# A change to a kernel

A Trainium2 kernel in raw Bass. Each change is traced through the code before it is run; then its result is given, and at the end why.

## The inputs

From the reference program:

~~~python
D_MODEL = 1024
BATCH = 1
SEQ = 1024
DEPTH = 1
GRID_W = 64
CTX_LEN = 256
EPS = 1e-6
ROPE_THETA = 10000.0
Q_BLOCK = 128
BRANCH_WIDTH = D_MODEL // 2
N_BRANCH = 3
DA_HEADS = 4
DA_V_DIM = BRANCH_WIDTH // DA_HEADS
DA_QK_DIM = DA_V_DIM // 2
POOL_WINDOWS = (2, 4, 8, 16)
POOL_GROUPS = 4
POOL_GROUP = BRANCH_WIDTH // POOL_GROUPS
WA_HEAD_DIM = 64
WA_HEADS = BRANCH_WIDTH // WA_HEAD_DIM
WA_KV_HEADS = 2
WA_GROUP = WA_HEADS // WA_KV_HEADS
WA_WINDOW = 128
WA_BLOCK = 128
D_FF = ((8 * D_MODEL + 3 * 256 - 1) // (3 * 256)) * 256
IN_SPLITS = (
    DA_HEADS * 2 * DA_QK_DIM,
    DA_HEADS * 2 * DA_QK_DIM,
    DA_HEADS * DA_V_DIM,
    BRANCH_WIDTH,
    WA_HEADS * WA_HEAD_DIM,
    WA_KV_HEADS * WA_HEAD_DIM,
    WA_KV_HEADS * WA_HEAD_DIM,
    N_BRANCH * D_MODEL,
)
kernel_name = 'hybrid_diffattn_pool_swa_adaln_block'
_drawn_inputs = setup_inputs
def setup_inputs(seed: int = 0) -> dict:
    key = jax.random.key(seed)
    ks = jax.random.split(key, 17)
    def nrm(k, shape, s):
        return jax.random.normal(k, shape, jnp.float32) * s
    return {
        'x': nrm(ks[0], (BATCH, SEQ, D_MODEL), 1.0),
        'c': nrm(ks[1], (BATCH, D_MODEL), 1.0),
        'ctx': nrm(ks[2], (BATCH, CTX_LEN, D_MODEL), 1.0),
        'c_ctx': nrm(ks[3], (D_MODEL,), 1.0),
        'w_ada': nrm(ks[4], (DEPTH, D_MODEL, 6 * D_MODEL), 0.5 * D_MODEL ** -0.5),
        'b_ada': nrm(ks[5], (DEPTH, 6 * D_MODEL), 0.02),
        'norm_g': 1.0 + nrm(ks[6], (DEPTH, 4, D_MODEL), 0.02),
        'w_in': nrm(ks[7], (DEPTH, D_MODEL, IN_WIDTH), D_MODEL ** -0.5),
        'da_lambda': nrm(ks[8], (DEPTH, 4, DA_QK_DIM), 0.1),
        'da_subln_g': 1.0 + nrm(ks[9], (DEPTH, DA_V_DIM), 0.02),
        'pool_w': nrm(ks[10], (DEPTH, POOL_GROUPS, POOL_GROUP, POOL_GROUP), POOL_GROUP ** -0.5),
        'pool_scale': 1.0 + nrm(ks[11], (DEPTH, BRANCH_WIDTH), 0.02),
        'wa_sink': nrm(ks[12], (DEPTH, WA_HEADS), 0.5),
        'w_branch': nrm(ks[13], (DEPTH, N_BRANCH, BRANCH_WIDTH, D_MODEL), BRANCH_WIDTH ** -0.5),
        'w_out': nrm(ks[14], (DEPTH, D_MODEL, D_MODEL), D_MODEL ** -0.5),
        'w_ffn_in': nrm(ks[15], (DEPTH, D_MODEL, 2 * D_FF), D_MODEL ** -0.5),
        'w_ffn_out': nrm(ks[16], (DEPTH, D_FF, D_MODEL), D_FF ** -0.5),
    }
def setup_inputs(seed=0):
    import zlib
    import numpy as np
    out = dict(_drawn_inputs(seed))
    spreads = {}
    factors = {'norm_g': 4.145, 'da_lambda': 5.024, 'da_subln_g': 8.0, 'pool_scale': 8.0, 'wa_sink': 8.0}
    for name, (base, spread) in spreads.items():
        noise = np.random.default_rng([zlib.crc32(name.encode()), seed]).standard_normal(out[name].shape)
        drawn = base * np.exp(spread * noise) if base else spread * noise
        out[name] = jnp.asarray(drawn.astype(out[name].dtype))
    for name, factor in factors.items():
        out[name] = (out[name] * factor).astype(out[name].dtype)
    return out
~~~

## The kernel

This version passes the check below. Parts that the changes do not touch are left out, as marked.

~~~python
import math
from contextlib import ExitStack
import numpy as np
import concourse.bass as bass
from concourse import mybir
F32 = mybir.dt.float32
F32R = mybir.dt.float32r
BF16 = mybir.dt.bfloat16
ALU = mybir.AluOpType
ACT = mybir.ActivationFunctionType
AX = mybir.AxisListType
P = 128
D = 1024
SEQ = 1024
CTX = 256
TOK = SEQ + CTX
KC = D // P
TL = SEQ // P
TT = TOK // P
HALF = 512
# ... lines 21 to 24 left out
HD = 64
# ... lines 26 to 40 left out
KH = KC // 2
def parts_product(pe, out, stat, mov, first, last, onto=False):
    (sh, sl), (mh, ml) = stat, mov
    pe.matmul(out, sh, mh, start=first, stop=False, skip_group_check=onto)
    pe.matmul(out, sh, ml, start=False, stop=False, skip_group_check=onto)
    return pe.matmul(out, sl, mh, start=False, stop=last, skip_group_check=onto)
class Chain:
    def __init__(self, eng, sem, base=0):
        self.eng, self.sem, self.base, self.n = eng, sem, base, 0
    def did(self, ins):
        ins.then_inc(self.sem, 1)
        self.n += 1
    def settle(self):
        self.eng.wait_ge(self.sem, self.base + self.n)
    def link(self, ins):
        self.did(ins)
        self.settle()
def wide_product(pe, outs, stat, movs, first, last):
    sh, sl = stat
    for out, (mh, ml) in zip(outs, movs):
        pe.matmul(out, sh, mh, start=first, stop=False)
        pe.matmul(out, sh, ml, start=False, stop=False)
    for out, (mh, ml) in zip(outs, movs):
        mm = pe.matmul(out, sl, mh, start=False, stop=last)
# ... lines 65 to 70 left out
def mixer_in(nc, sem, banks, io, keep):
    h_hi, h_lo, ident, neg_lam, sub_g = (keep[n] for n in ("h_hi", "h_lo", "ident", "neg_lam", "sub_g"))
# ... lines 73 to 78 left out
    PAIRS = "ggrgrururgrgr" + "g" * 7
    NP = len(PAIRS)
    order = {kind: [p for p in range(NP) if PAIRS[p] == kind] for kind in "gru"}
    before = lambda kinds, p: sum(PAIRS[i] in kinds for i in range(p))
    assert [len(order[k]) for k in "gru"] == [12, 6, 2]
    with ExitStack() as ctx:
# ... lines 85 to 88 left out
        xt = [over(4096 * c, f"xt{c}", [P, 4, D]) for c in range(2)]
        xt.append(xt[0])
        ada = [piece(room, 4096 + 1024 * j) for j in range(4)] + [over(4096 + 1024 * j, f"ada{j}", [P, KC, P])[:] for j in range(4)]
        k_set = lambda j, at: (over(at, f"kw_hi{j}", [P, KC, P], F32R), over(at + 1024, f"kw_lo{j}", [P, KC, P], F32R),
# ... lines 93 to 95 left out
        v_hi, v_lo = (over(5120 * j, n, [P, KC, 2 * VW], F32R) for j, n in enumerate(("v_hi", "v_lo")))
# ... lines 97 to 99 left out
        kw_hi, kw_lo, kw_raw = zip(*k_sets)
# ... lines 101 to 123 left out
        xr = [room[:, 2048 + 1024 * j:3072 + 1024 * j] for j in range(2)]
        x_hi = [room[:, 4096 + 1024 * j:5120 + 1024 * j].bitcast(F32R) for j in range(2)]
        cos, sin = room[:, 6144:7168], room[:, 7168:8192]
        SWAP = [d ^ 1 for d in range(32)]
        LATE = [14, 15, 16, 17]
        late_w = [piece(room, at) for at in (0, 1024, 6144, 7168)]
        late_acc = room[:, 2048:4096]
        late_in, late_used, late_out = [sem(f"pr_late{j}") for j in range(4)], sem("pr_late_used"), sem("pr_late_out")
        cond, econd, silu = sb("cond", [P, 2, KC]), sb("econd", [P, 2, KC]), sb("silu", [P, KC, 2])
        ada_b, norm_g = sb("ada_b", [P, 48]), sb("norm_g", [P, 4, KC])
# ... lines 134 to 136 left out
        rows = spare[0:2, 512:1024].rearrange("p (a n) -> p a n", a=2)
        row_bank = lambda k: banks[(6, 7, 2, 3)[k % 4]]
# ... lines 139 to 144 stand in the diff
        turned, full_ready, hi_ready, dve = sem("in_turned"), sem("in_full"), sem("in_hi"), sem("in_dve")
        lo_ready = [sem(f"in_lo{j}") for j in range(2)]
# ... lines 147 to 150 left out
        kh_ready, kl_ready, kc_done, kc_hi, kc_lo = (sem(f"in_{n}") for n in ("kh", "kl", "kc_done", "kc_hi", "kc_lo"))
        kc_out = [sem(f"in_kc_out{j}") for j in range(2)]
        kq_done, kq_copied = sem("in_kq_done"), sem("in_kq_copied")
        t1_sum, t3_sum, t2_sum, t4_sum = (sem(f"in_{n}_sum") for n in ("t1", "t3", "t2", "t4"))
# ... lines 155 to 158 left out
        c11, c12, c21, c22, sigmoids = sem("pr_c11"), sem("pr_c12"), sem("pr_c21"), sem("pr_c22"), sem("pr_sig")
        ost_out, rope_out = [sem(f"pr_ost_out{j}") for j in range(2)], [sem(f"pr_rope_out{j}") for j in range(2)]
        table_in, rot_ready, rx_ready, rx_hi, rx_lo = (sem(f"pr_{n}") for n in ("table", "rot", "rx", "rx_hi", "rx_lo"))
# ... lines 162 to 172 left out
        def parted(p):
            return tiles_of(p)[:1] + (tiles_of(p - 1)[1:] if p else [])
        def place(rt):
            if rt == 0:
                return 12
            n, j = divmod(rt - 1, 2)
            return n + 4 * j if n < 4 else 8 + 2 * (n - 4) + j
# ... lines 180 to 196 stand in the diff
            sp.dma_start(xt[1][:], xv[:, 4:8, :]).then_inc(x_in[1], 16)
            sp.wait_ge(turned, 8)
            sp.dma_start(xt[2][:, 0:2, :], cv).then_inc(x_in[2], 16)
# ... lines 200 to 203 left out
            def load_k(j):
                src = io["w_kw"] if j == 4 else io["w_pairs"][j, 1]
                sp.dma_start(kw_raw[j][:], src).then_inc(kw_in[j], 16)
# ... lines 207 to 222 left out
                store_v(t)
            sp.wait_ge(v_done, TT)
# ... lines 225 to 235 stand in the diff
            sp.wait_ge(kq_done, 2)
            load_raw(1)
            def store_rope(rt, s):
                sp.wait_ge(rx_lo, rt + 1)
                sp.dma_start(io["qk"][place(rt), 0, :, 0:SEQ], x_hi[s].bitcast(F32)).then_inc(rope_out[s], 16)
                sp.dma_start(io["qk"][place(rt), 1, :, 0:SEQ], xr[s]).then_inc(rope_out[s], 16)
            for p in range(NP):
# ... lines 243 to 250 stand in the diff
                        sp.wait_ge(late_used, first)
                    else:
# ... lines 253 to 258 stand in the diff
                    sp.wait_ge(late_out, 16)
                    for j in range(2):
# ... lines 261 to 264 left out
                if PAIRS[p] != "r":
                    dst = io["gates"].rearrange("i m p n -> (i m) p n") if PAIRS[p] == "g" else io["u"]
                    first = 2 * before(PAIRS[p], p)
# ... lines 268 to 270 left out
                    sp.wait_ge(c12, p + 1)
                    sp.dma_start(dst[first], ost[:, 0:2, :].rearrange("p a n -> p (a n)")).then_inc(ost_out[0], 16)
# ... lines 273 to 275 left out
                    sp.wait_ge(c21, p + 1)
                    sp.dma_start(dst[first + 1], ost[:, 2:4, :].rearrange("p a n -> p (a n)")).then_inc(ost_out[1], 16)
            for j in range(2):
                sp.wait_ge(ost_out[j], 16 * before("gu", NP))
        @block.tensor
        def _(pe):
            def transposes(u):
                c, k = UN[u]
                pe.wait_ge(xn_ready, CH[c][-1] + 1)
                if u >= 2:
                    pe.wait_ge(full_ready, u - 1)
                for j in range(len(CH[c])):
                    mm = pe.transpose(banks[4 + u % 2][:, j * P:(j + 1) * P], xt[c][:, j, k * P:(k + 1) * P], ident[:])
                mm.then_inc(turned, 1)
            def turn_rows(k):
                pe.wait_ge(row_ready, k + 1)
# ... lines 292 to 302 stand in the diff
                                       start=(kk == 0), stop=(kk == KC - 1))
# ... lines 304 to 311 stand in the diff
                    pe.wait_ge(v_copied, 2 * (t - 1))
                tok = slice(t * P, (t + 1) * P)
# ... lines 314 to 327 left out
            for j in range(5):
# ... lines 329 to 331 left out
                if j == 4:
                    pe.wait_ge(kc_lo, 1)
                for k in range(KC):
                    mm = parts_product(pe, banks[4 + j % 4][:, 0:CTX], (kw_hi[j][:, k, :], kw_lo[j][:, k, :]),
# ... lines 336 to 345 stand in the diff
            ONTO = (3, 5, 6)
            for p in range(NP):
                for i in range(PRODUCTS):
# ... lines 349 to 351 left out
                    if p == 1 and i == 0:
                        pe.wait_ge(kc_lo, 5)
                        pe.wait_ge(kq_copied, 2)
                    if p >= 2 and i in (0, 1, 2, 4):
                        pe.wait_ge({0: c11, 1: c12, 2: c21, 4: u2_ready}[i], p - 1)
# ... lines 357 to 359 left out
                    for k in range(KH):
                        if p == 0 and i in (1, 2, 4, 6):
                            pe.wait_ge(cut_lo[{1: "T1", 2: "T3", 4: "T2", 6: "T4"}[i]], k + 1)
                        mm = parts_product(pe, out, (w_hi[i][:, k, :], w_lo[i][:, k, :]), at_k(MOVING[i], k),
# ... lines 364 to 368 left out
        SUMS = {1: 2, 2: 1, 4: 3, 5: 4}
        @block.scalar
# ... lines 371 to 378 stand in the diff
                act.wait_ge(mean_ready, c + 1)
                act.activation(rs[:, a:b], ss[:, a:b], ACT.Sqrt).then_inc(rs_ready, 1)
            def modulate(u):
# ... lines 382 to 390 left out
                dst = ctx_full[k % 4] if c == 2 else hf[c][:, k, :]
                act.activation(dst, banks[4 + u % 2][:, 0:w], ACT.Identity, scale=A[:, k, i:i + 1],
                               bias=shift[:, k, i:i + 1]).then_inc(full_ready, 1)
            def values(t):
# ... lines 395 to 397 left out
                for n in range(2):
                    act.activation(v_st[t % 2][:, n * VW:(n + 1) * VW], banks[2 * (t % 2) + n][:, 0:VW], ACT.Copy).then_inc(v_copied, 1)
            def k_weight_hi(j):
                act.wait_ge(kw_in[j], 16)
                act.activation(kw_hi[j][:], kw_raw[j][:], ACT.Copy).then_inc(kh_ready, 1)
            def moving_hi(name, b, src, k):
                act.activation(at_k(b, k)[0] if b is not T4 else b[0][k],
                               src[:, k, :] if b is not T4 else src[:, k, :].rearrange("p (a n) -> p a n", a=2),
                               ACT.Copy).then_inc(cut_hi[name], 1)
            def k_context(j):
                act.wait_ge(kc_done, j + 1)
                if j == 0:
                    for s in range(2):
                        act.wait_ge(v_out[s], 16 * TT // 2)
                if j >= 2:
                    act.wait_ge(kc_out[j % 2], 16 * (j // 2))
                act.activation(kc_st[j % 2][:, 0, :].bitcast(F32R), banks[4 + j % 4][:, 0:CTX], ACT.Copy).then_inc(kc_hi, 1)
# ... lines 415 to 422 stand in the diff
            statistics(0)
            for u in range(0, 8):
                modulate(u)
            for k in range(KC):
                if k % 2 == 0:
                    act.wait_ge(wv_in[k // 2], 16)
                act.activation(v_hi[:, k, :], v_raw[:, k, :], ACT.Copy).then_inc(vh_ready, 1)
# ... lines 430 to 455 left out
            def weight_hi(p, i):
# ... lines 457 to 464 left out
                act.activation(w_hi[i], source(p, i), ACT.Copy).then_inc(w_hi_ready, 1)
            k_context(0)
            k_weight_hi(4)
            k_context(1)
            act.wait_ge(kc_done, 2)
# ... lines 470 to 485 stand in the diff
            for k in range(KH):
                moving_hi("T4", T4, T4f, k)
# ... lines 488 to 495 left out
            def first_product(p):
# ... lines 497 to 502 left out
                act.activation(t1, banks[4 * (p % 2)], ACT.Copy).then_inc(t1_ready, 1)
            def second_product(p):
# ... lines 505 to 507 left out
                act.activation(z[:], banks[4 * (p % 2) + 2], ACT.Copy).then_inc(p5_ready, 1)
            def upper_left(p):
                act.wait_ge(acc_done, p * PRODUCTS + 4)
                if PAIRS[p] == "r":
                    act.wait_ge(rope_out[0], 32 * (before("r", p) + 1))
                    act.activation(xr[0][:, 0:HALF], banks[4 * (p % 2)], ACT.Copy).then_inc(c11, 1)
                else:
                    act.wait_ge(ost_out[0], 16 * before("gu", p))
                    act.activation(ost[:, 0, :], banks[4 * (p % 2)], ACT.Sigmoid if PAIRS[p] == "g" else ACT.Copy).then_inc(c11, 1)
            def gate(p, done, part):
                if PAIRS[p] == "g":
                    act.wait_ge(done, p + 1)
                    act.activation(ost[:, part, :], ost[:, part, :], ACT.Sigmoid).then_inc(sigmoids, 1)
            def rope_hi(rt, s):
                act.wait_ge(rx_ready, rt + 1)
                if rt == 0:
                    act.wait_ge(cut_lo["T3"], KH)
                act.activation(x_hi[s], xr[s], ACT.Copy).then_inc(rx_hi, 1)
# ... lines 526 to 531 stand in the diff
                second_product(p)
                for rt, j in parted(p):
                    if j:
                        rope_hi(rt, j)
# ... lines 536 to 540 left out
                if more:
                    weight_hi(p + 1, 3)
                    weight_hi(p + 1, 4)
# ... lines 544 to 553 stand in the diff
            src = ctx_full[k % 4] if c == 2 else hf[c][:, k, :]
            eng.wait_ge(hi_ready, u + 1)
            eng.tensor_tensor(h_lo[:, k, t0:t0 + w], src, h_hi[:, k, t0:t0 + w].bitcast(F32), ALU.subtract)\
               .then_inc(lo_ready[u % 2], 1)
        def moving_lo(eng, name, b, src, k):
            eng.wait_ge(cut_hi[name], k + 1)
            part = src[:, k, :].rearrange("p (a n) -> p a n", a=2) if b is T4 else src[:, k, :]
            eng.tensor_tensor(at_k(b, k)[1], part, at_k(b, k)[0].bitcast(F32), ALU.subtract).then_inc(cut_lo[name], 1)
        @block.gpsimd
        def _(pool):
# ... lines 564 to 566 left out
            def rope_cos(rt, s):
                if rt == 0:
                    pool.wait_ge(kq_copied, 2)
                    pool.wait_ge(table_in, 32)
                    pool.wait_ge(cut_lo["T2"], KH)
                else:
                    p = order["r"][(rt - 1) // 2]
                    pool.wait_ge(c21 if s else c11, p + 1)
                    pool.wait_ge(c22 if s else c12, p + 1)
                    pool.wait_ge(rx_ready, rt)
                pool.tensor_tensor(rot, xr[s], cos, ALU.mult).then_inc(rot_ready, 1)
# ... lines 578 to 584 left out
            pool.tensor_tensor(T3f, B22f, T3f, ALU.subtract).then_inc(t3_sum, 1)
# ... lines 586 to 593 left out
            for p in range(NP):
                more, roped = p + 1 < NP, tiles_of(p)
# ... lines 596 to 603 left out
        def _(v):
            ch = Chain(v, dve)
            def copy_rows(k):
                v.wait_ge(ada_used, 2 * k + 2)
                if k >= 2:
                    v.wait_ge(row_turned, k - 1)
                v.tensor_copy(rows[:, k % 2, :], row_bank(k)[0:2, 0:2 * P]).then_inc(row_ready, 1)
            def modulation(k):
                v.wait_ge(row_turned, k + 1)
                ps = row_bank(k)[:, 2 * P:2 * P + 4]
                v.tensor_scalar(shift[:, k, :], ps[:, 0:2], ada_b[:, k:k + 1], None, ALU.add).then_inc(ab_ready, 1)
                v.tensor_scalar(A[:, k, :], ps[:, 2:4], scale_b[:, k:k + 1], norm_g[:, 0, k:k + 1], ALU.add, ALU.mult)\
                 .then_inc(ab_ready, 1)
            def statistics(c):
                a, b = CH[c][0], CH[c][-1] + 1
                v.wait_ge(sq_done, b)
                v.tensor_scalar(ss[:, a:b], ss[:, a:b], 1.0 / D, EPS, ALU.mult, ALU.add).then_inc(mean_ready, 1)
                v.wait_ge(rs_ready, c + 1)
                ch.link(v.reciprocal(rs[:, a:b], rs[:, a:b]))
                for t in CH[c]:
                    v.tensor_scalar(xt[c][:, t - a, :], xt[c][:, t - a, :], rs[:, t:t + 1], None, ALU.mult).then_inc(xn_ready, 1)
            def unit(u):
                c, k = UN[u]
                w, t0 = len(CH[c]) * P, CH[c][0] * P
                src = ctx_full[k % 4] if c == 2 else hf[c][:, k, :]
                v.wait_ge(full_ready, u + 1)
                v.tensor_copy(h_hi[:, k, t0:t0 + w], src).then_inc(hi_ready, 1)
                if u % 2 == 0:
                    low_part(v, u)
            def k_weight_lo(j):
                v.wait_ge(kh_ready, j + 1)
                v.tensor_tensor(kw_lo[j][:], kw_raw[j][:], kw_hi[j][:].bitcast(F32), ALU.subtract).then_inc(kl_ready, 1)
            def k_context(j):
# ... lines 637 to 648 stand in the diff
                                             scale=1.0, scalar=0.0, op0=ALU.mult, op1=ALU.add,
                                             accum_out=lamd[:, i:i + 1])
            ins.then_inc(lam_dots, 1)
            v.wait_ge(lam_exp, 1)
# ... lines 653 to 665 stand in the diff
            statistics(1)
            for u in range(8, 16):
                unit(u)
# ... lines 669 to 671 left out
            for u in range(16, len(UN)):
                unit(u)
            def s13(p):
                left, right = raw[p % 2]
                v.wait_ge(raw_in[p % 2], 32 * (p // 2 + 1))
                if p:
                    v.wait_ge(w_lo_ready, p * PRODUCTS - 4)
                v.tensor_tensor(s3[:], left[:, 0:KH], right[:, 0:KH], ALU.subtract).then_inc(s_ready, 1)
                v.wait_ge(s_ready, p * 4 + 1)
                v.tensor_tensor(right[:, 0:KH], right[:, 0:KH], right[:, KH:KC], ALU.add).then_inc(s_ready, 1)
# ... lines 682 to 693 left out
            k_context(0)
            k_weight_lo(4)
# ... lines 696 to 711 stand in the diff
            for k in range(KH):
                moving_lo(v, "T2", T2, T1f, k)
# ... lines 714 to 717 left out
            def shared(p):
                v.wait_ge(acc_done, p * PRODUCTS + 5)
                v.wait_ge(t1_ready, p + 1)
                for done in (c22, c12, c21):
# ... lines 722 to 724 left out
            def target(p, row, half):
                if PAIRS[p] == "r":
                    v.wait_ge(rope_out[row], 32 * (before("r", p) + 1 - row))
                    return xr[row][:, half * HALF:(half + 1) * HALF]
# ... lines 729 to 737 left out
            def upper_right(p):
                v.wait_ge(acc_done, p * PRODUCTS + 6)
                v.tensor_tensor(target(p, 0, 1), u2, banks[4 * (p % 2) + 2], ALU.add).then_inc(c12, 1)
            def lower_left(p):
                v.wait_ge(acc_done, p * PRODUCTS + 7)
                v.tensor_tensor(target(p, 1, 0), u2, banks[4 * (p % 2) + 3], ALU.add).then_inc(c21, 1)
            def rope_swap(rt, s):
                if rt == 0:
                    v.wait_ge(kq_copied, 2)
                    v.wait_ge(table_in, 32)
                    v.wait_ge(cut_lo["T2"], KH)
                else:
                    p = order["r"][(rt - 1) // 2]
                    v.wait_ge(c21 if s else c11, p + 1)
                    v.wait_ge(c22 if s else c12, p + 1)
                    v.wait_ge(rx_ready, rt)
                ch.did(v.stream_shuffle(sw, xr[s], SWAP))
            def rope_sin():
                ch.settle()
                ch.did(v.tensor_tensor(sw, sw, sin, ALU.mult))
            def rope_sum(rt, s):
                ch.settle()
                v.wait_ge(rot_ready, rt + 1)
                v.tensor_tensor(xr[s], rot, sw, ALU.add).then_inc(rx_ready, 1)
# ... lines 762 to 794 stand in the diff
                        rope_lo(rt, j)
                if roped:
                    rope_sin()
                if more:
# ... lines 799 to 804 stand in the diff
                lower_right(p)
                if more:
                    s4(p + 1)
                if roped:
# ... lines 809 to 820 stand in the diff
    split = lambda tile, part: io["qk"][tile, part].rearrange("(s d) n -> d s n", d=HD)
    for part, a in ((0, 0), (1, HD)):
# ... lines 823 to 829 left out
def load_window_qk(io, sp, kv, buffers, landed):
    qs, k_st, k_sw = buffers
    k = io["qk"][12]
    for dst, a, part in ((k_st, 0, 0), (k_st, HD, 1), (k_sw, 0, 1), (k_sw, HD, 0)):
        for d0, s0, w in ((0, SEQ, CTX), (CTX, 0, SEQ)):
            sp.dma_start(dst[a:a + HD, d0:d0 + w].bitcast(F32), k[part, kv * HD:(kv + 1) * HD, s0:s0 + w]).then_inc(landed, 16)
    for n in range(2):
        for part, a in ((0, 0), (1, HD)):
            src = io["qk"][8 + 2 * kv + n, part].rearrange("(s d) n -> d s n", d=HD)
            sp.dma_start(qs[n][a:a + HD, :, 0:SEQ].bitcast(F32), src[:, :, 0:SEQ]).then_inc(landed, 16)
def diff(nc, sem, banks, io, keep):
    psum, ident, neg_lam, o, ss = keep["psum"], keep["ident"], keep["neg_lam"], keep["o"], keep["o_ss"]
# ... lines 842 to 844 left out
    with ExitStack() as ctx:
# ... lines 846 to 860 left out
        WW = SEQ + 2 * PAD
        G, PIECES, RING_P = len(POOL_WINDOWS), 2 * KC, 3
        upad, inv = sb("upad", [P, WW]), sb("inv", [P, SEQ])
        win = [sb(f"win{j}", [P, WW]) for j in range(2)]
        late_w = [sb(f"late_w{j}", [P, KC, P]) for j in range(RING_P)]
# ... lines 866 to 877 left out
        def slot(it, i, what):
            n = 3 * (i - LAG_TURN) + RING.index(what)
# ... lines 880 to 882 left out
        def _(sp):
            def load_piece(n):
                if n >= RING_P:
                    sp.wait_ge(piece_used, n - RING_P + 1)
                sp.dma_start(late_w[n % RING_P][:], io["w_ada"][2 * KC + n if n < KC else 4 * KC + n]).then_inc(piece_in[n % RING_P], 16)
# ... lines 888 to 910 left out
        def _(pool):
            ch = Chain(pool, pool_step)
            ch.did(pool.memset(upad[:, 0:PAD], 0.0))
            ch.link(pool.memset(upad[:, PAD + SEQ:], 0.0))
            for g, w in enumerate(POOL_WINDOWS):
                pool.wait_ge(u_in, 32 * (g + 1))
                src, width, step, i = upad, WW, 1, 0
                while step < w:
                    dst = win[i]
                    ch.link(pool.tensor_tensor(dst[:, 0:width - step], src[:, 0:width - step], src[:, step:width], ALU.add))
                    src, width, step, i = dst, width - step, 2 * step, 1 - i
                other = win[i]
                ch.link(pool.tensor_tensor(other[:, 0:SEQ], src[:, PAD - w // 2:PAD - w // 2 + SEQ], inv[:], ALU.mult))
# ... lines 924 to 927 left out
            silu_x = keep["silu_x"]
# ... lines 929 to 989 left out
        def _(act):
# ... lines 991 to 997 left out
            def copy_out(it, i, what):
# ... lines 999 to 1001 left out
                act.activation(at[t % 2][:, tiles[0]:tiles[-1] + 1, :],
                               banks[6 + b].rearrange("p (k n) -> p k n", n=P), ACT.Copy).then_inc(free[b], 1)
            def copy_last(it, i):
# ... lines 1005 to 1007 left out
                if t >= 1:
                    act.activation(o[:, bass.ds(it * TILES + (t - 1), 1), :].rearrange("p a n -> p (a n)"),
                                   banks[6 + b][:, 2 * P:3 * P], ACT.Copy, scale=rec[:, (t - 1) % 4, 0:1]).then_inc(o_ready, 1)
# ... lines 1011 to 1040 left out
        def _(v):
            def maximum(ch, it, i, s):
                v.wait_ge(sc_done[s], it * TILES + i + 1)
                ch.link(v.tensor_reduce(mx[:, s:s + 1], psum[:, 3 * s * HALF:3 * s * HALF + TOK], AX.X, ALU.max))
                v.tensor_scalar(neg_m[:, i % 2, s:s + 1], mx[:, s:s + 1], -SCALE, None, ALU.mult).then_inc(neg_ready[s], 1)
# ... lines 1046 to 1051 left out
            def combine(it, t):
# ... lines 1053 to 1055 left out
                v.scalar_tensor_tensor(out=a[t % 2][:], in0=e[t % 2][1][:], scalar=c1[:, t % 2:t % 2 + 1],
                                       in1=e[t % 2][0][:], op0=ALU.mult, op1=ALU.add).then_inc(a_ready, 1)
# ... lines 1058 to 1072 left out
def window(nc, sem, banks, io, keep):
    psum, ident, y_hi, y_lo = keep["psum"], keep["ident"], keep["y_hi"], keep["y_lo"]
# ... lines 1075 to 1081 left out
    with ExitStack() as ctx:
# ... lines 1083 to 1139 left out
        def _(sp):
# ... lines 1141 to 1144 left out
            for i in range(2):
                sp.dma_start(row_in_sb[2 * i], io["b_ada"][0:1, (2 + 3 * i) * D:(3 + 3 * i) * D].to_broadcast([P, D])).then_inc(rows_in, 16)
                sp.dma_start(row_in_sb[2 * i + 1], io["norm_g"][1 + 2 * i:2 + 2 * i, :].to_broadcast([P, D])).then_inc(rows_in, 16)
# ... lines 1148 to 1247 left out
        def _(act):
# ... lines 1249 to 1266 left out
            def output_hi(kv, u):
                b, used = slot(kv, "out", u)
                act.wait_ge(turned[b], used + 1)
                dst = y_hi[2][:, bass.ds(kv * 2 + u % 2, 1), u // 2 * P:(u // 2 + 1) * P].rearrange("p a q -> p (a q)")
# ... lines 1271 to 1336 left out
        def _(v):
# ... lines 1338 to 1362 left out
            def copy_out(kv, u, part):
                b, used = slot(kv, "turn", u, part)
                v.wait_ge(turned[b], used + 1)
                for n0, s, k0, cnt in split_runs(squares(u)[part]):
                    ins = v.tensor_copy(pt[u % 2][:, s, k0:k0 + cnt, :],
# ... lines 1368 to 1422 left out
def merge(nc, sem, banks, io, keep):
# ... lines 1424 to 1426 left out
    with ExitStack() as ctx:
# ... lines 1428 to 1435 left out
        small_in, one_ready, sums_done = sem("mg_small_in"), sem("mg_one"), sem("mg_sums")
# ... lines 1437 to 1493 left out
        def _(v):
# ... lines 1495 to 1508 left out
            with v.Fori(0, TURNS // 2) as it:
                ch = Chain(v, dve, it * OWN + SETUP)
                for q in range(4):
# ... lines 1512 to 1514 left out
                    for i in range(3):
                        r = (3 * q + i) % 4
                        v.wait_ge(acc_done, t * 3 + i + 8)
                        ins = v.tensor_tensor(out if i == 0 else tmp[:], psum[:, 2 * r * HALF:2 * (r + 1) * HALF],
# ... lines 1519 to 1527 left out
def residual(nc, sem, banks, io, keep):
    psum, ident, m, h2, b1_hi, b1_lo = (keep[n] for n in ("psum", "ident", "m", "h2", "b1_hi", "b1_lo"))
# ... lines 1530 to 1532 left out
    with ExitStack() as ctx:
# ... lines 1534 to 1542 left out
        x_in, x_out = ([sem(f"rs_{n}{j}") for j in range(2)] for n in ("x_in", "x_out"))
# ... lines 1544 to 1697 left out
def ffn_in(nc, sem, banks, io, keep):
    psum, h2 = keep["psum"], keep["h2"]
    PRODUCTS = 7
    with ExitStack() as ctx:
# ... lines 1702 to 1715 left out
        src = {T1: h2[:, 0:KH, 0:HALF], T3: h2[:, 0:KH, HALF:SEQ], T2: h2[:, 0:KH, 0:HALF], B22: h2[:, KH:KC, HALF:SEQ],
# ... lines 1717 to 1795 left out
        def source(q, i):
            gate, up = raw[q % 2]
# ... lines 1798 to 1906 left out
        def _(v):
            def s13(p, q):
                gate, up = raw[q % 2]
                v.wait_ge(w_in[q % 2], (p - q % 2) * 16 + 32)
                if q:
                    v.wait_ge(w_lo_ready, p * PRODUCTS - 4)
                v.tensor_tensor(s3[:], gate[:, 0:KH], up[:, 0:KH], ALU.subtract).then_inc(s_ready, 1)
                v.wait_ge(s_ready, p * 4 + 1)
                v.tensor_tensor(up[:, 0:KH], up[:, 0:KH], up[:, KH:KC], ALU.add).then_inc(s_ready, 1)
            def s2(p, q):
                gate, up = raw[q % 2]
# ... lines 1918 to 1920 left out
            def s4(p, q):
                gate, up = raw[q % 2]
# ... lines 1923 to 1992 left out
def ffn_out(nc, sem, banks, io, keep):
    psum, f_raw, f_in, w_raw, w_in = keep["psum"], keep["f_raw"], keep["f_in"], keep["stage"], keep["u_in"]
    T = 4
# ... lines 1996 to 1998 left out
    with ExitStack() as ctx:
# ... lines 2000 to 2007 left out
        x_in, row_in = [sem(f"fo_x_in{t}") for t in range(T)], sem("fo_row_in")
# ... lines 2009 to 2151 left out
def tables():
# ... lines 2153 to 2159 left out
    cos, sin = np.cos(ang).astype(f), np.sin(ang).astype(f)
# ... lines 2161 to 2171 left out
def lay_out(x, c, ctx, c_ctx, w_ada, b_ada, norm_g, w_in, da_lambda, da_subln_g, pool_w, pool_scale, wa_sink,
# ... lines 2173 to 2186 left out
    cT = a(np.stack([np.asarray(c)[0], np.asarray(c_ctx)]).reshape(2, KC, P).transpose(2, 0, 1))
# ... lines 2188 to 2198 left out
def program(nc, io, upto=99):
    with ExitStack() as ctx:
        lasting = lambda name: ctx.enter_context(nc.semaphore(name))
        taken = []
        def sem(name):
            taken.append(nc.alloc_semaphore(name=name))
            return taken[-1]
        tensor = lambda stack, n, s, d=F32, side="left": stack.enter_context(nc.sbuf_tensor(n, s, d, side=side))
        psum = ctx.enter_context(nc.psum_tensor("psum", [P, 8 * HALF], F32))
        banks = [psum[:, i * HALF:(i + 1) * HALF] for i in range(8)]
# ... lines 2209 to 2278 left out
    io = {k: nc.dram_tensor(f"in_{k}", a.shape, mybir.dt.from_np(a.dtype), kind="ExternalInput").ap()
          for k, a in laid.items()}
    for k, shape in SCRATCH.items():
        io[k] = nc.dram_tensor(f"{k}_dram", shape, F32, kind="Internal").ap()
# ... lines 2283 to 2286 left out
~~~

## The check

Each version is built for the chip and then run in the instruction-level simulator with its race detector on. The run must end, and the outputs must be finite and agree with the reference within bounds. A version can fail by a data race, a semaphore race, a deadlock, NaN or inf, wrong values, a read of memory that it has not written, or a refusal by the build. The simulator fills memory that was never written with NaN and refuses most reads of bytes that still belong to an earlier tile.

## Change 1, to the kernel above

~~~diff
--- before.py
+++ after.py
@@ -139,6 +139,8 @@
         row_ready, row_turned = sem("in_rows"), sem("in_rows_turned")
         ss, rs = sb("ss", [P, TT]), sb("rs", [P, TT])
         small_in, x_in = sem("in_small"), [sem(f"in_x{c}") for c in range(3)]
+        cond_in = sem("in_cond")
+        x0_in = [sem(f"in_x0_{t}") for t in range(4)]
         ada_in, wv_in = [sem(f"in_ada{j}") for j in range(ADA_BUFS)], [sem(f"in_wv{j}") for j in range(4)]
         e_ready, silu_ready, ada_used, ab_ready = sem("in_e"), sem("in_silu"), sem("in_ada_used"), sem("in_ab")
         sq_done, mean_ready, rs_ready, xn_ready = sem("in_sq"), sem("in_mean"), sem("in_rs"), sem("in_xn")
@@ -180,17 +182,20 @@
         block = ctx.enter_context(nc.Block())
         @block.sync
         def _(sp):
-            for dst, src in ((cond[:], io["cT"]), (ada_b[:], io["b_adaT"]), (norm_g[:], io["norm_gT"]), (ident[:], io["ident"]),
+            sp.dma_start(cond[:], io["cT"]).then_inc(cond_in, 16)
+            for dst, src in ((ada_b[:], io["b_adaT"]), (norm_g[:], io["norm_gT"]), (ident[:], io["ident"]),
                              (sub_g[:], io["sub_g"])):
                 sp.dma_start(dst, src).then_inc(small_in, 16)
             sp.dma_start(spare[:, 0:4 * HD], io["da_lambda"].to_broadcast([P, 4 * HD])).then_inc(small_in, 16)
             xv = io["x"].rearrange("(t p) d -> p t d", p=P)
             cv = io["ctx"].rearrange("(t p) d -> p t d", p=P)
-            sp.dma_start(xt[0][:], xv[:, 0:4, :]).then_inc(x_in[0], 16)
             for i in range(ADA):
                 if i >= ADA_BUFS:
                     sp.wait_ge(ada_used, i - ADA_BUFS + 1)
                 sp.dma_start(ada[i % ADA_BUFS], io["w_ada"][i // 2 + KC * (i % 2)]).then_inc(ada_in[i % ADA_BUFS], 16)
+                if i in (1, 3, 5, 7):
+                    t = i // 2
+                    sp.dma_start(xt[0][:, t, :], xv[:, t, :]).then_inc(x0_in[t], 16)
             for j in range(4):
                 sp.dma_start(v_raw[:, 2 * j:2 * j + 2, :], io["w_v"][:, 2 * j:2 * j + 2, :]).then_inc(wv_in[j], 16)
             sp.wait_ge(ada_used, ADA)
@@ -225,11 +230,12 @@
             load_k(4)
             load_raw(0)
             store_v(9)
-            sp.wait_ge(t2_sum, 1)
-            sp.wait_ge(t3_sum, 1)
-            sp.dma_start(cos, io["cos"]).then_inc(table_in, 16)
-            sp.dma_start(sin, io["sin"]).then_inc(table_in, 16)
             for j in range(5):
+                if j == 3:
+                    sp.wait_ge(t2_sum, 1)
+                    sp.wait_ge(t3_sum, 1)
+                    sp.dma_start(cos, io["cos"]).then_inc(table_in, 16)
+                    sp.dma_start(sin, io["sin"]).then_inc(table_in, 16)
                 sp.wait_ge(kc_lo, j + 1)
                 sp.dma_start(io["qk"][4 + j if j < 4 else 12, :, :, SEQ:TOK].rearrange("a p n -> p a n"), kc_st[j % 2])\
                   .then_inc(kc_out[j % 2], 16)
@@ -243,8 +249,6 @@
                 if p + 2 < NP:
                     sp.wait_ge(w_lo_ready, PRODUCTS * (p + 1))
                     load_raw(p + 2)
-                for rt, s in sorted(parted(p)):
-                    store_rope(rt, s)
                 if p in LATE:
                     first = 4 * LATE.index(p)
                     if first:
@@ -253,6 +257,8 @@
                         sp.wait_ge(rx_ready, 1 + 2 * len(order["r"]))
                     for j in range(4):
                         sp.dma_start(late_w[j], io["w_ada"][3 * KC + first + j]).then_inc(late_in[j], 16)
+                for rt, s in sorted(parted(p)):
+                    store_rope(rt, s)
                 if p == LATE[-1] + 1:
                     sp.wait_ge(late_used, 2 * KC)
                     sp.dma_start(io["late"], late_acc).then_inc(late_out, 16)
@@ -292,11 +298,15 @@
                 for j in range(2):
                     mm = pe.transpose(row_bank(k)[:, 2 * P + 2 * j:2 * P + 2 * j + 2], rows[:, k % 2, j * P:(j + 1) * P], ident[0:2, 0:2])
                 mm.then_inc(row_turned, 1)
+            BETWEEN = {12: 1, 13: 2, 14: 3, 15: 4}
+            pe.wait_ge(small_in, 80)
             pe.wait_ge(silu_ready, 1)
             for k in range(KC):
                 if k >= 4:
                     pe.wait_ge(ab_ready, 2 * (k - 3))
                 for i in (2 * k, 2 * k + 1):
+                    if i in BETWEEN:
+                        transposes(BETWEEN[i])
                     pe.wait_ge(ada_in[i % ADA_BUFS], 16 * (i // ADA_BUFS + 1))
                     for kk in range(KC):
                         mm = pe.matmul(row_bank(k)[0:2, (i % 2) * P:(i % 2 + 1) * P], silu[:, kk, :], ada[i % ADA_BUFS][:, kk, :],
@@ -304,8 +314,12 @@
                     mm.then_inc(ada_used, 1)
                 if k:
                     turn_rows(k - 1)
-                transposes(k)
+                if k == 5:
+                    transposes(0)
+            transposes(5)
             turn_rows(KC - 1)
+            transposes(6)
+            transposes(7)
             for t in range(TT):
                 c = t // 4
                 if t >= 2:
@@ -336,10 +350,10 @@
                                        (h_hi[:, k, SEQ:TOK], h_lo[:, k, SEQ:TOK]), k == 0, k == KC - 1)
                 mm.then_inc(kc_done, 1)
             for n in (1, 0):
-                pe.wait_ge(kc_lo, 4 - n)
+                pe.wait_ge(kc_lo, 3 - n)
                 tok = slice(n * HALF, (n + 1) * HALF)
                 for k in range(KC):
-                    mm = parts_product(pe, banks[7 - n], (kw_hi[4][:, k, :], kw_lo[4][:, k, :]),
+                    mm = parts_product(pe, banks[6 - n], (kw_hi[4][:, k, :], kw_lo[4][:, k, :]),
                                        (h_hi[:, k, tok], h_lo[:, k, tok]), k == 0, k == KC - 1)
                 mm.then_inc(kq_done, 1)
             BANK = (0, 2, 3, 0, 1, 2, 3)
@@ -371,8 +385,11 @@
         def _(act):
             def statistics(c):
                 a, b = CH[c][0], CH[c][-1] + 1
-                act.wait_ge(x_in[c], 16)
+                if c:
+                    act.wait_ge(x_in[c], 16)
                 for t in CH[c]:
+                    if c == 0:
+                        act.wait_ge(x0_in[t], 16)
                     if t:
                         act.wait_ge(sq_done, t)
                     act.activation(junk, xt[c][:, t - a, :], ACT.Square, accum_out=ss[:, t:t + 1]).then_inc(sq_done, 1)
@@ -415,8 +432,8 @@
             def k_window(n):
                 act.wait_ge(kq_done, 2 - n)
                 act.wait_ge(cut_lo["T4"], KH)
-                act.activation(xr[0][:, n * HALF:(n + 1) * HALF], banks[7 - n], ACT.Copy).then_inc(kq_copied, 1)
-            act.wait_ge(small_in, 96)
+                act.activation(xr[0][:, n * HALF:(n + 1) * HALF], banks[6 - n], ACT.Copy).then_inc(kq_copied, 1)
+            act.wait_ge(cond_in, 16)
             act.activation(econd[:], cond[:], ACT.Exp, scale=-1.0).then_inc(e_ready, 1)
             act.wait_ge(lam_dots, 1)
             act.activation(lamd[:, 2:4], lamd[:, 0:2], ACT.Exp).then_inc(lam_exp, 1)
@@ -470,16 +487,16 @@
             act.wait_ge(t1_sum, 1)
             for k in range(KH):
                 moving_hi("T1", T1, T1f, k)
+            k_context(2)
             weight_hi(0, 0)
-            k_context(2)
+            k_context(3)
+            k_context(4)
             weight_hi(0, 1)
-            k_context(3)
             weight_hi(0, 2)
             act.wait_ge(kc_done, 4)
             act.wait_ge(t3_sum, 1)
             for k in range(KH):
                 moving_hi("T3", T3, T3f, k)
-            k_context(4)
             weight_hi(0, 3)
             act.wait_ge(kc_done, 5)
             act.wait_ge(t4_sum, 1)
@@ -526,6 +543,8 @@
             for p in range(NP):
                 more, roped = p + 1 < NP, tiles_of(p)
                 first_product(p)
+                if p:
+                    gate(p - 1, c21, 2)
                 if more:
                     weight_hi(p + 1, 0)
                     weight_hi(p + 1, 1)
@@ -544,10 +563,10 @@
                 gate(p, c22, 3)
                 if more:
                     weight_hi(p + 1, 5)
-                gate(p, c12, 1)
                 if more:
                     weight_hi(p + 1, 6)
-                gate(p, c21, 2)
+                gate(p, c12, 1)
+            gate(NP - 1, c21, 2)
         def low_part(eng, u):
             c, k = UN[u]
             w, t0 = len(CH[c]) * P, CH[c][0] * P
@@ -637,12 +656,12 @@
                 v.wait_ge(kc_hi, j + 1)
                 v.tensor_tensor(kc_st[j % 2][:, 1, :].bitcast(F32R), banks[4 + j % 4][:, 0:CTX], kc_st[j % 2][:, 0, :], ALU.subtract)\
                  .then_inc(kc_lo, 1)
-            v.wait_ge(small_in, 96)
             v.wait_ge(e_ready, 1)
             ch.link(v.tensor_scalar(econd[:], econd[:], 1.0, None, ALU.add))
             ch.link(v.reciprocal(econd[:], econd[:]))
             v.tensor_tensor(silu[:].rearrange("p k c -> p c k"), cond[:], econd[:], ALU.mult).then_inc(silu_ready, 1)
             ch.did(v.tensor_tensor(keep["silu_x"][:], cond[:, 0, :], econd[:, 0, :], ALU.mult))
+            v.wait_ge(small_in, 80)
             ch.did(v.tensor_scalar(scale_b, ada_b[:, KC:2 * KC], 1.0, None, ALU.add))
             for i in range(2):
                 ins = v.tensor_tensor_reduce(out=lamp[:, i, :], in0=lamv[:, 2 * i, :], in1=lamv[:, 2 * i + 1, :],
@@ -653,13 +672,27 @@
             ch.did(v.scalar_tensor_tensor(out=neg_lam[:], in0=lamd[:, 3:4], scalar=-LAM_INIT, in1=lamd[:, 2:3],
                                           op0=ALU.add, op1=ALU.subtract))
             ch.link(v.tensor_scalar(sub_g[:], sub_g[:], 1.0 - LAM_INIT, None, ALU.mult))
+            copy_rows(0)
+            for k in range(3):
+                copy_rows(k + 1)
+                modulation(k)
             statistics(0)
-            copy_rows(0)
-            for k in range(KC):
-                if k + 1 < KC:
-                    copy_rows(k + 1)
-                modulation(k)
-                unit(k)
+            copy_rows(4)
+            modulation(3)
+            copy_rows(5)
+            modulation(4)
+            unit(0)
+            unit(1)
+            copy_rows(6)
+            modulation(5)
+            unit(2)
+            copy_rows(7)
+            modulation(6)
+            unit(3)
+            unit(4)
+            modulation(7)
+            for u in range(5, 8):
+                unit(u)
             for k in range(KC):
                 v.wait_ge(vh_ready, k + 1)
                 v.tensor_tensor(v_lo[:, k, :], v_raw[:, k, :], v_hi[:, k, :].bitcast(F32), ALU.subtract).then_inc(vl_ready, 1)
@@ -696,16 +729,16 @@
             k_context(1)
             for k in range(KH):
                 moving_lo(v, "T1", T1, T1f, k)
+            k_context(2)
             v.wait_ge(cut_lo["T1"], KH)
             v.wait_ge(t3_sum, 1)
             v.tensor_tensor(T1f, B22f, T1f, ALU.subtract).then_inc(t2_sum, 1)
+            k_context(3)
+            k_context(4)
             v.wait_ge(t2_sum, 1)
+            s13(0)
             v.tensor_tensor(T4f, T4f, T1f, ALU.subtract).then_inc(t4_sum, 1)
-            k_context(2)
-            s13(0)
-            k_context(3)
             s2(0)
-            k_context(4)
             for k in range(KH):
                 moving_lo(v, "T4", T4, T4f, k)
             s4(0)
@@ -762,33 +795,32 @@
             def rope_lo(rt, s):
                 v.wait_ge(rx_hi, rt + 1)
                 v.tensor_tensor(xr[s].bitcast(F32R), xr[s], x_hi[s].bitcast(F32), ALU.subtract).then_inc(rx_lo, 1)
-            def late_sums(first):
+            def late_sum(p, j):
+                if p not in LATE:
+                    return
                 silu_x = keep["silu_x"]
-                if first == 0:
+                n = 4 * LATE.index(p) + j
+                out = late_acc[:, n * P:(n + 1) * P]
+                if n == 0:
                     v.wait_ge(rope_out[0], 32 * 7)
-                if first == 8:
+                if n == 8:
                     v.wait_ge(rope_out[1], 32 * 6)
-                for j in (0, 2):
-                    outs = [late_acc[:, (first + j + a) * P:(first + j + a + 1) * P] for a in range(2)]
-                    for k in range(KC):
-                        for a, out in enumerate(outs):
-                            if k == 0:
-                                v.wait_ge(late_in[j + a], 16 * (first // 4 + 1))
-                                ins = v.tensor_scalar(out, late_w[j + a][:, 0, :], silu_x[:, 0:1], None, ALU.mult)
-                            else:
-                                v.wait_ge(dve, ch.n - (a == 0 or k < KC - 1))
-                                ins = v.scalar_tensor_tensor(out=out, in0=late_w[j + a][:, k, :], scalar=silu_x[:, k:k + 1], in1=out,
-                                                             op0=ALU.mult, op1=ALU.add)
-                            if k < KC - 1:
-                                ch.did(ins)
-                            else:
-                                ins.then_inc(late_used, 1)
+                v.wait_ge(late_in[j], 16 * (n // 4 + 1))
+                ch.link(v.tensor_scalar(out, late_w[j][:, 0, :], silu_x[:, 0:1], None, ALU.mult))
+                for k in range(1, KC):
+                    ins = v.scalar_tensor_tensor(out=out, in0=late_w[j][:, k, :], scalar=silu_x[:, k:k + 1], in1=out,
+                                                 op0=ALU.mult, op1=ALU.add)
+                    if k < KC - 1:
+                        ch.link(ins)
+                    else:
+                        ins.then_inc(late_used, 1)
             for p in range(NP):
                 more, roped = p + 1 < NP, tiles_of(p)
                 if more:
                     s13(p + 1)
                 if roped:
                     rope_swap(*roped[0])
+                late_sum(p, 0)
                 read_early(p)
                 for rt, j in parted(p):
                     if j:
@@ -799,6 +831,7 @@
                     s2(p + 1)
                 if roped:
                     rope_sum(*roped[0])
+                late_sum(p, 1)
                 shared(p)
                 if len(roped) > 1:
                     rope_swap(*roped[1])
@@ -809,12 +842,12 @@
                     rope_lo(*roped[0])
                 if len(roped) > 1:
                     rope_sin()
+                late_sum(p, 2)
                 upper_right(p)
                 if len(roped) > 1:
                     rope_sum(*roped[1])
                 lower_left(p)
-                if p in LATE:
-                    late_sums(4 * LATE.index(p))
+                late_sum(p, 3)
 HEAD_DMAS = 7
 def load_head(io, sp, h, buffers, landed):
     q, k, ks, val = buffers
~~~

### Trace

1. Hunks in order.
 - New semaphores `cond_in` and `x0_in[0..3]`.
 - SP: `cond` gets its own semaphore, `small_in` ends at 80, and `xt[0]` arrives as four DMAs between the ada pieces.
 - SP: the `cos`/`sin` loads move in front of store j=3.
 - SP: `store_rope` moves behind the late loads.
 - PE: a `small_in` wait is added, and the transposes of units 0-7 are spread from k=5 on.
 - PE: `kq` goes to banks 5 and 6 with `kc_lo` waits of 2 and 3.
 - ACT: `x0_in` waits, `k_window` banks, `k_context` order and gate order.
 - DVE: the `small_in` wait, the modulation/unit order, the `k_context`/`s13`/T4 order, and `late_sum` split into four places.

2. Small inputs. `small_in` now collects `ada_b`, `norm_g`, `ident`, `sub_g` and `spare`: 5 x 16 = 80. PE and DVE both wait for 80. ACT reads `cond` after `cond_in` 16. DVE reads `cond` after `e_ready`, which ACT raises after that wait, so the order is transitive. `scale_b` and the lambda rows are read after `small_in` 80. Pool's opening lines are left out and show no changed wait. The full count of each DMA semaphore is used, as the Trainium skill's DMA page requires.

3. `xt[0]`. Pieces t=0..3 follow i=1,3,5,7, all before the first `ada_used` wait at i=8. ACT waits `x0_in[t]` before each Square; DVE follows through `sq_done` 4. The ctx load over `xt[0]` still waits `turned` 8, and unit 7 raises the eighth. Shapes are [P, D] on both sides.

4. Can the front deadlock? PE: mm 0-7 with turns 0-2, then k=4 needs `ab_ready` 2.
 - DVE: copy 0, copy 1, mod 0, copy 2, mod 1, copy 3 (`ada_used` 8), mod 2, all before statistics. `ab_ready` reaches 6.
 - PE k=4 does mm 8,9 and turn 3; k=5 does mm 10,11 and turn 4. Turn 4 needs `row_ready` 5, and copy 4 needs `ada_used` 10 and `row_turned` 3: met. T0 then needs `xn_ready` 4, raised by statistics.
 - k=6: `ab_ready` 6 is met. T1, mm12, T2 (`full_ready` 1), mm13, turn 5 (copy 5 needs `ada_used` 12, after mod 3 with `row_turned` 4): met.
 - DVE: mod 4, units 0 and 1 (`full_ready` 2 needs T1), copy 6 (`ada_used` 14): met.
 - k=7: `ab_ready` 8 is met by mod 3. T3, mm14, T4 (`full_ready` 3), mm15, turn 6. DVE mod 5, unit 2, copy 7 (`ada_used` 16), mod 6.
 - T5 wants `full_ready` 4, turn 7 wants `row_ready` 8, T6 wants 5, T7 wants 6. Units 3 and 4 need unit 4's transpose, already issued. Mod 7 follows turn 7. No cycle.

5. Do moved accesses share a row bank? Bank 6 serves k=0 and 4: mm8 waits `ab_ready` 2, after mod 0 read it. Bank 3 serves k=3 and 7: mm14 waits 8, after mod 3. `rows[k%2]` is guarded by `row_turned` k-1. The transposes use banks 4 and 5 between finished matmul groups. The left-out definition of `junk` decides whether copies 0-3, now before `statistics(0)`, could touch the same bytes; no printed line makes them overlap.

6. kq banks. Context j uses bank 4+j%4: 4,5,6,7,4. For n=1, bank 5 held j=1, and `kc_lo` 2 means its last reader finished. For n=0, bank 6 held j=2, covered by `kc_lo` 3. `k_window` reads `banks[6 - n]`, the same two. Pair 1 starts in banks 4-7 after `kc_lo` 5 and `kq_copied` 2, which also covers bank 7.

7. Context stores. ACT context 2 needs `kc_out[0]` 16 (store 0), 3 needs `kc_out[1]` 16 (store 1), 4 needs `kc_out[0]` 32 (store 2, after `kc_lo` 3). None lies behind the new `t2_sum` wait at j=3. DVE reaches t2 after contexts 0-2 and T1. ACT issues contexts 3 and 4 before `weight_hi(0, 1)`, whose sum comes from `s13(0)` after DVE context 4: consistent. `T4f` still follows the `t2_sum` wait, and the tables keep both sum waits.

8. Gates. The old order of `sigmoids` per pair was parts 3, 1, 2. The new order is 3, 1, then 2 in the next iteration: the same sequence, so the counts seen by SP keep their meaning. Can `first_product(p+1)` need the store of pair p? Its raw data was loaded at SP iteration p-1, its weights were cut in iteration p, and its banks wait for pair p-1. DVE writes the lower `ost` half of p+1 only in iteration p+1, after ACT can run the delayed gate. `upper_left(p+1)` needs `ost_out[0]`, whose gate part 1 ended iteration p. The tail gate covers pair 19.

9. Late sums at p=14. SP waits `rx_ready` 13, met in DVE iteration 13, loads four pieces, and only then runs `store_rope(12, 1)`. DVE `late_sum(14, 0)` precedes `rope_lo(12, 1)` and needs `late_in[0]`, so the moved store removes the cycle that would otherwise stand. It also waits `rope_out[0]` 224: rt 0,1,3,...,11 are seven stores, the last issued at SP iteration 13. Columns n=0..7 fill `xr[0]`; n=8 at p=16 waits `rope_out[1]` 192, six stores.

10. At p=15 SP needs `late_used` 4, given by `late_sum(14, 3)`. Before it, SP needs gate(14, c21), reached after `first_product(15)`, which needs no late load of iteration 15. DVE `late_sum(15, 0)` then gets `late_in[0]` 32. At p=17 the last n is 15, `late_used` reaches 16, and SP stores at p=18. Does each accumulation see its predecessor? The Vector page says a same-engine read-after-write needs a semaphore; `ch.link` supplies it at k=0..6, and the last step raises `late_used` only.

11. Forecast. The riskiest accesses are the `kq` matmuls into banks 5 and 6, closed by `pe.wait_ge(kc_lo, 3 - n)`, and the late-load/rope-store order, closed by the loads standing first in SP's iteration. No printed line leaves a fault; the left-out placement of `junk` and Pool's opening waits remain the residual risk. The version is expected to pass.

Verdict before the run: it passes the check (chance of passing: 86 in 100).

### Result

The version passed the check.

## Why change 1 passed

A near version deadlocked:

~~~text
DeadlockException: Deadlock detected!
simulate(): machine quiescent with 49 timeline(s) still parked — deadlock:
  core 0 I-283: parked on SemWait { wait: SyncWait { sync_type: semaphore, id: 202, ant_name: Some("pr_rx_lo"), wait_mode: sem_ge_imm, wait_value: Some(13), wait_reg: None }, receive_overhead_ns: 0 }
  core 0 I-2873: parked on SemWait { wait: SyncWait { sync_type: semaphore, id: 187, ant_name: Some("pr_z"), wait_mode: sem_ge_imm, wait_value: Some(15), wait_reg: None }, receive_overhead_ns: 29 }
[cut]
~~~

From that version to this one:

~~~diff
--- before.py
+++ after.py
@@ -250,6 +250,4 @@
                     sp.wait_ge(w_lo_ready, PRODUCTS * (p + 1))
                     load_raw(p + 2)
-                for rt, s in sorted(parted(p)):
-                    store_rope(rt, s)
                 if p in LATE:
                     first = 4 * LATE.index(p)
@@ -260,4 +258,6 @@
                     for j in range(4):
                         sp.dma_start(late_w[j], io["w_ada"][3 * KC + first + j]).then_inc(late_in[j], 16)
+                for rt, s in sorted(parted(p)):
+                    store_rope(rt, s)
                 if p == LATE[-1] + 1:
                     sp.wait_ge(late_used, 2 * KC)
~~~

The riskiest place is SP iteration 14, because change 1 moves the first late sum from the end of DVE's iteration to near its start.

The last "r" pair is 12, so `parted(14)` is the one tile rt=12, s=1. `store_rope(12, 1)` waits `rx_lo` 13. That value comes from `rope_lo(12, 1)`, which stands after `late_sum(p, 0)` in DVE's iteration 14. At p=14 that sum waits `late_in[0]` 16, and only SP's late loads raise it.

This version issues those loads first. Their own wait, `rx_ready` 1 + 2*6 = 13, was met in DVE's iteration 13. DVE therefore runs the sum, then `rope_lo`, and SP can store.

The near version had `store_rope` ahead of the loads. SP would wait for DVE, and DVE for loads SP had not issued. The message shows `pr_rx_lo` parked at 13, exactly that store's wait. The `pr_z` wait at 15 is likely another engine stalled behind DVE in pair 14; its lines are left out.

The rule comes from the code: an in-order queue must issue a load before a wait whose increment depends on that load. The kernel before the change also stored first, but its `late_sums` ran after `rope_lo`, so no cycle existed there.

On a chip. No chip run of this version is shown, and a pass in the simulator leaves that open.

The trace in hindsight. The forecast was right. Step 9 decided it: it found the wait for `late_in[0]` ahead of `rope_lo(12, 1)` and said the moved store removes the cycle. The near version's parked `pr_rx_lo` at 13 confirms this.

Step 2 rested partly on Pool's unprinted opening lines and step 5 on the unprinted placement of `junk`. Step 8 rested partly on unprinted waits around `first_product` and the `ost` stores. The pass settles these doubts for the simulator only.

To carry over. When work that consumes a DMA moves earlier on a compute engine, check that the issuing queue has no earlier wait whose increment that engine gives only after the moved work. Test it at the first iteration that loads and the last that stores.
